# A change to a kernel

A Trainium2 kernel in raw Bass. Each change is traced through the code before it is run; then its result is given, and at the end why.

## The inputs

From the reference program:

~~~python
D_MODEL = 1024
BATCH = 1
SEQ = 512
DEPTH = 2
CTX_LEN = 256
GRID_W = 64
FOURIER_WIDTH = D_MODEL // 4
N_FOURIER_HEADS = 4
FOURIER_HEAD_DIM = FOURIER_WIDTH // N_FOURIER_HEADS
V_HEAD_DIM = 64
QK_NOPE_DIM = 64
QK_ROPE_DIM = 32
QK_HEAD_DIM = QK_NOPE_DIM + QK_ROPE_DIM
N_MLA_HEADS = (D_MODEL - FOURIER_WIDTH) // V_HEAD_DIM
MLA_WIDTH = N_MLA_HEADS * V_HEAD_DIM
Q_LORA_RANK = 384
KV_LORA_RANK = 128
MIX_WIDTH = FOURIER_WIDTH + MLA_WIDTH
IN_PROJ_WIDTH = FOURIER_WIDTH + Q_LORA_RANK + KV_LORA_RANK + QK_ROPE_DIM
D_FF = 2816
CONV_WIDTH = 3
ROPE_THETA = 10000.0
NORM_EPS = 1e-6
Q_BLOCK = 128
SOFTMAX_SCALE = QK_HEAD_DIM ** -0.5
N_MOD = 6
A_HEADS = 4
A_DK = 128
A_DV = 128
CONV_K = 4
B_HEADS = 4
B_DK = 128
B_DV = 128
CHUNK = 64
C_HEADS = 16
C_KV_HEADS = 4
C_GROUP = C_HEADS // C_KV_HEADS
C_HD = 64
WINDOW = 128
D_FF_2 = 4 * D_MODEL
PLE_DIM = 256
EPS = 1e-6
N_EVEN = (DEPTH + 1) // 2
N_ODD = DEPTH // 2
A_QK = A_HEADS * A_DK
A_V = A_HEADS * A_DV
def setup_inputs(seed=0):
    out = dict(first_inputs(seed))
    for name, value in second_inputs(seed + 1).items():
        if name != "x":
            out[name + "_2"] = value
    return out
def setup_inputs(seed=0):
    import zlib
    import numpy as np
    out = dict(_drawn_inputs(seed))
    spreads = {}
    factors = {'g_mix': 8.0,
     'b_fourier': 6.483,
     'g_q_a': 8.0,
     'g_kv_a': 8.0,
     'g_ffn': 4.046,
     'b_dw': 4.325,
     'i_bias_b_2': 200.0,
     'sinks_c_2': 2.7}
    for name, (base, spread) in spreads.items():
        noise = np.random.default_rng([zlib.crc32(name.encode()), seed]).standard_normal(out[name].shape)
        drawn = base * np.exp(spread * noise) if base else spread * noise
        out[name] = __import__('jax').numpy.asarray(drawn.astype(out[name].dtype))
    for name, factor in factors.items():
        out[name] = (out[name] * factor).astype(out[name].dtype)
    return out
~~~

## The kernel

This version passes the check below. Parts that the changes do not touch are left out, as marked.

~~~python
from contextlib import ExitStack, contextmanager
import numpy as np
import concourse.bass as bass
from concourse import mybir
from concourse.alu_op_type import AluOpType as ALU
ACT = mybir.ActivationFunctionType
F32 = mybir.dt.float32
I32 = mybir.dt.int32
AX = mybir.AxisListType.X
ds = bass.ds
P = 128
D = 1024
KT = D // P
NL, NC = 512, 256
# ... lines 15 to 24 left out
CHUNK = 64
# ... lines 26 to 33 left out
WSLOTS = 3
# ... lines 35 to 40 left out
    at, n = {}, 0
# ... lines 42 to 52 left out
        at[name] = n
        n += cols
    return at, n
COL, NV = vector_columns()
def shape_constants():
    parts = {}
# ... lines 59 to 65 left out
    parts["cos1"] = np.tile(np.cos(ang), (8, 1))
    parts["sin1"] = np.tile(np.concatenate([-np.sin(ang), np.sin(ang)]), (4, 1))
# ... lines 68 to 107 left out
    at, n = {}, 0
    for name, a in parts.items():
        at[name] = (n, a.shape[1])
        n += a.shape[1]
    return at, np.concatenate([np.asarray(a, np.float32) for a in parts.values()], 1)
# ... lines 113 to 120 left out
    for l, first in enumerate(([("projA", 16), ("projB", 16), ("outAB", 8)], [("qkv", 12), ("outC", 8)])):
# ... lines 122 to 134 left out
def tiles(a):
# ... lines 136 to 144 left out
    def up(self):
        assert self.base <= self.lane.raised < self.base + self.n
        self.lane.raised += 1
        return self.lane.sem, self.step
    def at(self, k):
        assert 0 < k <= self.n
        return self.lane.sem, self.step * (self.base + k)
class Tiles:
    def __init__(self, hi, lo):
        self.hi, self.lo = hi, lo
    def high(self, k):
        return self.hi.at(k + 1)
    def __call__(self, k):
        return self.lo.at(k + 1)
LANES = {"pe": 24, "act": 32, "dve": 42, "pool": 8, "dma": 10, "ada": 8}
class Core:
# ... lines 161 to 169 left out
        self.WHI = sb("WHI", WSLOTS * UN, dt=F32R)
        self.WLO = sb("WLO", WSLOTS * UN, dt=F32R)
        self.VEC = sb("VEC", NV)
        self.MOD = sb("MOD", DEPTH * NMOD * KT * 2)
        self.ONES = sb("ONES", P)
        self.ID = sb("ID", P)
        self.RS = sb("RS", W)
# ... lines 177 to 179 left out
        self.RC = sb("RC", 16)
# ... lines 181 to 185 left out
        self.PS = stack.enter_context(nc.psum_tensor("PS", [P, 8 * 512], F32))
# ... lines 187 to 190 left out
        self.units_done = sem("units_done")
        self.pos = self.fetched = self.hi_made = self.lo_made = 0
        self.bank_free = {}
# ... lines 194 to 197 left out
    def mark(self, engine, n=1):
        lanes = self.lanes[engine]
        self.turn[engine] += 1
        return Mark(lanes[self.turn[engine] % len(lanes)], n, 16 if engine in ("dma", "ada") else 1)
# ... lines 202 to 211 left out
    def room(self, n, dt=F32):
# ... lines 213 to 226 left out
        self.high = None
# ... lines 228 to 231 left out
    def bank(self, b, n=512, lo=0, p0=0, p1=P):
        return self.PS[p0:p1, 512 * b + lo:512 * b + lo + n]
    def x(self, k, lo=0, n=NL):
        return self.X[:, k * self.stride + lo:k * self.stride + lo + n]
    def h(self, k, lo=0, n=NL):
        return self.H[:, k * self.stride + lo:k * self.stride + lo + n]
    def ht(self, j, lo=0, n=NL):
# ... lines 239 to 244 left out
    def vec(self, name, j=0, n=1):
        a = COL[name] + j
        return self.VEC[:, a:a + n]
    def a(self, lo, n, p0=0, p1=P):
# ... lines 249 to 268 left out
def split_hi(c, act, upto):
    while c.hi_made < min(upto, len(c.order)):
# ... lines 271 to 273 left out
        if p >= WSLOTS:
            act.wait_ge(c.units_done, p - WSLOTS + 1)
        act.activation(c.WHI[:, w:w + UN], c.RING[:, r:r + UN], ACT.Copy).then_inc(c.w_hi, 1)
        c.hi_made += 1
def split_lo(c, dve, upto):
    while c.lo_made < min(upto, len(c.order)):
# ... lines 280 to 282 left out
        dve.tensor_tensor(c.WLO[:, w:w + UN], c.RING[:, r:r + UN], c.WHI[:, w:w + UN].bitcast(F32), ALU.subtract).then_inc(c.w_lo, 1)
# ... lines 284 to 286 left out
MIXED = 5
def accumulator(c, p, n, slots=3):
    if n <= NL:
        return [(c.bank(banks_of(p, n, slots)[0], n), 0, n)]
    first, second = banks_of(p, n, slots)
    return [(c.bank(first), 0, NL), (c.bank(second, n - NL), NL, n - NL)]
def banks_of(p, n, slots):
    if slots == MIXED:
        return [4 + p % 2] if n <= NL else [2 * (p % 2), 2 * (p % 2) + 1]
# ... lines 296 to 302 stand in the diff
    cols = lambda j: width(j) if width else n
    ks = order or list(range(kt))
    block = c.stage()
    @block.tensor
    def _(pe):
        def begin(j):
            p = pos + j
            for b in banks_of(p, cols(j), slots):
                for token in c.bank_free.get(b, ()):
                    pe.wait_ge(*token)
                c.bank_free[b] = [free(j)]
            pe.wait_ge(c.w_lo, p + 1)
        def products(j, k, which=range(3)):
# ... lines 316 to 322 stand in the diff
            if k == ks[-1] and z == 2:
                mm.then_inc(c.units_done, 1)
# ... lines 325 to 339 stand in the diff
                weave(pe, k)
            if after <= k < after + third:
                if k == after:
                    begin(group)
                products(group, k - after)
            if tick is not None and k % 2:
                tick(pe, 2)
        for j in range(group, count):
            if fill is not None:
                fill(pe, j)
            first = third if j == group else 0
# ... lines 351 to 356 stand in the diff
    def turns(eng, take, split, then):
        if before is not None:
            before(eng)
        split(c, eng, pos + WSLOTS)
        for j in range(count):
            if tick is not None and j != 1:
                tick(eng, KT)
            if soon is not None and eng is c.nc.vector:
                soon(eng, j)
            eng.wait_ge(c.units_done, pos + j + 1)
            if take is not None:
                take(eng, j, accumulator(c, pos + j, cols(j), slots))
# ... lines 369 to 373 left out
    def _(act):
        turns(act, scalar, split_hi, scalar2)
    @block.vector
    def _(dve):
        turns(dve, vector, split_lo, vector2)
    @block.sync
    def _(sp):
        if early is not None:
            early(sp)
        for j in range(count):
            fetch(c, sp, args, min(pos + j + 2 + WSLOTS, last + SLOTS))
            if supply is not None:
                supply(sp, j)
    assert c.lo_made + SLOTS >= c.fetched
    c.pos += count
class AdaSet:
    def __init__(self, c, args, ring, rows, l, s, bank, slots):
        self.c, self.ring, self.rows, self.l, self.s, self.bank = c, ring, rows, l, s, bank
        self.source = args["w_ada"]
        self.slots = slots
        self.landed = [c.mark("ada", 2) for _ in range(KT)]
        self.summed = c.mark("pe", KT)
        self.copied = c.mark("act")
        self.turned = c.mark("pe")
        self.done = c.mark("dve", 2)
    def fetch(self, sp, k, emptied=None):
        if emptied is not None:
            sp.wait_ge(*emptied)
        for g in range(2):
            sp.dma_start(self.ring[self.slots[k]][g],
                         self.source[(self.l * 6 + 2 * self.s + g) * KT + k]).then_inc(*self.landed[k].up())
    def step(self, pe, k):
        c = self.c
        if k == 0:
            for token in c.bank_free.get(self.bank, ()):
                pe.wait_ge(*token)
# ... lines 410 to 424 left out
    def add(self, dve):
        c = self.c
        dve.wait_ge(*self.turned.at(1))
        sums = c.bank(self.bank).rearrange("p (q j t) -> p j q t", q=4, j=4)
        bias = c.vec(f"b_ada{self.l}", 16 * self.s, 16).rearrange("p (j q a) -> p j q a", j=4, a=1)
# ... lines 430 to 436 left out
class Squares:
    def __init__(self, c, nk, n, size, gain=None, room=None):
        self.c, self.nk, self.n, self.size, self.gain, self.room = c, nk, n, size, gain, room
        self.total = c.RS[:, 0:n] if room is None else room[:, 0:n]
        self.at = NC if room is None else NC + 8
        self.squared = c.mark("act", nk)
        self.added = c.mark("dve", nk - 2)
        self.summed = c.mark("pe")
# ... lines 445 to 449 left out
    def square(self, act, k, source, ready, bias=None):
# ... lines 451 to 459 left out
    def add(self, dve, k):
# ... lines 461 to 463 left out
        total = self.total
        dve.tensor_tensor(total, total, self.place(k), ALU.add).then_inc(*self.added.up())
    def sums(self, pe, fill=None):
        if not self.made:
            self.totals(pe)
            if fill is not None:
                fill()
            self.last(pe)
        return self.summed.at(1)
    def totals(self, pe, fresh=True):
        c = self.c
        self.made = True
        for token in c.bank_free.get(7, ()):
            pe.wait_ge(*token)
        pe.wait_ge(*self.added.at(self.nk - 2))
        for t in range(self.n // P):
            pe.matmul(c.bank(7, 1, self.at + t), self.total[:, t * P:(t + 1) * P], c.ONES[:, 0:1], start=(fresh and t == 0), stop=False,
                      skip_group_check=True)
    def last(self, pe):
        c = self.c
        pe.wait_ge(*self.squared.at(self.nk))
        for t in range(self.n // P):
            mm = pe.matmul(c.bank(7, 1, self.at + t), self.place(self.nk - 1)[:, t * P:(t + 1) * P], c.ONES[:, 0:1], start=False,
                           stop=True, skip_group_check=True)
        mm.then_inc(*self.summed.up())
class TwoSquares:
    def __init__(self, first, second):
        self.first, self.second = first, second
        self.n, self.nk = first.n, first.nk
# ... lines 493 to 498 left out
class LateSquares:
    def __init__(self, c, nk, n, size):
        self.c, self.nk, self.n, self.size = c, nk, n, size
# ... lines 502 to 504 left out
    def square(self, act, k, source, ready, bias=None):
# ... lines 506 to 508 left out
        act.activation(self.c.sq(k, self.n), source, ACT.Square).then_inc(*self.squared.up())
    def sum_tile(self, pe, k):
        c = self.c
        if k == 0:
            for token in c.bank_free.get(7, ()):
                pe.wait_ge(*token)
# ... lines 515 to 520 left out
    def sums(self, pe):
        for k in range(self.given, self.nk):
            self.sum_tile(pe, k)
        return self.added.at(self.nk)
class MeanSquare:
    def __init__(self, c, squares):
        self.c, self.squares = c, squares
        self.taken = c.mark("dve", 2)
    def make(self):
        c = self.c
        summed = []
        block = c.stage()
        @block.tensor
        def _(pe):
            summed.append(self.squares.sums(pe))
            c.bank_free[7] = [self.taken.at(1)]
        @block.vector
        def _(dve):
            m = c.RC[:, 4:8]
            dve.wait_ge(*summed[0])
# ... lines 541 to 547 stand in the diff
    floored = c.mark("dve") if mean is not None else None
    n = squares.n
# ... lines 550 to 579 stand in the diff
            embedding.copy(act, 0)
        if mean is not None:
            act.wait_ge(*floored.at(1))
            act.activation(c.RC[:, 0:nt], c.RC[:, 0:nt], ACT.Sqrt).then_inc(*sqrt.up())
        else:
            act.wait_ge(*summed[0])
            act.activation(c.RC[:, 0:nt], c.bank(7, nt, NC), ACT.Sqrt, bias=c.EPSC[:, 0:1],
                           scale=1.0 / squares.size).then_inc(*sqrt.up())
        if ahead:
            split_hi(c, act, c.pos + WSLOTS)
    @block.vector
    def _(dve):
        if mean is not None:
            dve.wait_ge(*mean.taken.at(2))
            dve.wait_ge(*summed[0])
            dve.scalar_tensor_tensor(c.RC[:, 0:nt], c.bank(7, nt, NC), 1.0 / squares.size, c.RC[:, 4:4 + nt], ALU.mult,
                                     ALU.add).then_inc(*floored.up())
        dve.wait_ge(*sqrt.at(1))
        dve.reciprocal(c.RC[:, 8:8 + nt], c.RC[:, 0:nt]).then_inc(*rec.up())
        if ahead:
            split_lo(c, dve, c.pos + WSLOTS)
    return spread
def two_roots(c, squares, over):
    mean, sqrt, rec, spread = c.mark("dve", 3), c.mark("act"), c.mark("dve"), c.mark("pe", 2)
    summed = []
    block = c.stage()
    def idle_products(pe, count):
        b = banks_of(c.pos + 1, squares.n, 3)[0]
        for token in c.bank_free.get(b, ()):
            pe.wait_ge(*token)
        for _ in range(count):
            pe.matmul(c.bank(b, P), c.ONES[:], c.ID[:], start=True, stop=True)
    @block.tensor
    def _(pe):
# ... lines 614 to 621 left out
        for token in c.bank_free.get(6, ()):
            pe.wait_ge(*token)
        pe.wait_ge(*rec.at(1))
        for b in (6, 7):
# ... lines 626 to 628 left out
            mm.then_inc(*spread.up())
        c.bank_free[6] = c.bank_free[7] = [over]
    @block.scalar
    def _(act):
        act.wait_ge(*mean.at(3))
        act.activation(c.RC[:, 0:8], c.RC[:, 0:8], ACT.Sqrt).then_inc(*sqrt.up())
    @block.vector
    def _(dve):
        both, own = c.RC[:, 0:4], c.RC[:, 4:8]
        dve.wait_ge(*summed[0])
        dve.wait_ge(*summed[1])
        dve.tensor_scalar(own, c.bank(7, 4, NC), 1.0 / D, EPS, ALU.mult, ALU.add).then_inc(*mean.up())
        dve.wait_ge(*mean.at(1))
        dve.tensor_scalar(both, own, EPS, None, ALU.mult).then_inc(*mean.up())
        dve.wait_ge(*mean.at(2))
        dve.scalar_tensor_tensor(both, c.bank(7, 4, NC + 8), 1.0 / D, both, ALU.mult, ALU.add).then_inc(*mean.up())
        dve.wait_ge(*sqrt.at(1))
        dve.reciprocal(c.RC[:, 8:16], c.RC[:, 0:8]).then_inc(*rec.up())
# ... lines 647 to 664 stand in the diff
                o = xh[:, k * xw + a:k * xw + a + m]
                if shift is None:
                    ins = act.activation(o, place(k, a, m), ACT.Copy)
                else:
                    ins = act.activation(o, place(k, a, m), ACT.Identity, bias=shift(k, q))
            ins.then_inc(*hi.up())
    @block.vector
    def _(dve):
        def scale(k):
            if k >= 3:
                dve.wait_ge(*lo.at(k - 2))
            for q, a, m in parts:
                ins = dve.scalar_tensor_tensor(place(k, a, m), c.x(k, a, m), gain(k, q), root_of(c, a, m), ALU.mult, ALU.mult)
            ins.then_inc(*scaled.up())
        if prep is not None:
            prep(dve)
        dve.wait_ge(*spread.at(1))
        scale(0)
        for k in range(nk):
            if k + 1 < nk:
                scale(k + 1)
            dve.wait_ge(*hi.at(k + 1))
            for q, a, m in parts:
                o = slice(k * xw + a, k * xw + a + m)
                if shift is None:
                    ins = dve.tensor_tensor(xl[:, o], place(k, a, m), xh[:, o].bitcast(F32), ALU.subtract)
# ... lines 691 to 696 stand in the diff
    nq = len(conds(squares.n))
    def prep(dve):
        if made is not None:
            dve.wait_ge(*made)
        for q in range(2):
            o = l * 2 * NMOD * KT + 2 * (part + 1) * KT + q
            dve.scalar_tensor_tensor(c.AV[:, q * KT:(q + 1) * KT], c.MOD[:, o:o + 2 * KT - 1:2], 1.0, c.vec(g, 0, KT),
                                     ALU.add, ALU.mult).then_inc(*gains.up())
        dve.wait_ge(*gains.at(2))
    return normalize(c, squares, lambda k, q: c.AV[:, q * KT + k:q * KT + k + 1], xp,
                     shift=lambda k, q: mod(c, l, part, k, q), prep=prep)
def pieces(c, source, xp, n, nk=KT):
    xh, xl, xw = xp
    hi, lo = c.mark("act", nk), c.mark("dve", nk)
    block = c.stage()
    @block.scalar
    def _(act):
        for k in range(nk):
            act.activation(xh[:, k * xw:k * xw + n], source(k, 0, n), ACT.Copy).then_inc(*hi.up())
    @block.vector
    def _(dve):
        for k in range(nk):
            dve.wait_ge(*hi.at(k + 1))
            q = slice(k * xw, k * xw + n)
            dve.tensor_tensor(xl[:, q], source(k, 0, n), xh[:, q].bitcast(F32), ALU.subtract).then_inc(*lo.up())
    return Tiles(hi, lo)
class Residual:
    def __init__(self, c, l, part, n, squares):
        self.c, self.l, self.part, self.n, self.squares = c, l, part, n, squares
        self.done = c.mark("dve", KT)
# ... lines 727 to 730 left out
        for q, (a, lo, m) in enumerate(acc):
# ... lines 732 to 737 left out
    def soon(self, dve, j):
        if self.squares is not None and j >= 2:
            self.squares.add(dve, j - 1)
def const(args, name, p=P):
    o, n = CAT[name]
    return args["consts"][0:p, o:o + n]
def ffn_up(c, args, l, n, xp, hidden, p0, m, ready, emptied, hooks):
    hh, hl, hw = hidden
    parts = conds(n)
# ... lines 747 to 749 left out
    gate, product, hi, lo_done = c.mark("act", m), c.mark("dve", m), c.mark("act", m), c.mark("dve", m)
# ... lines 751 to 756 left out
        for a, lo, w in acc:
# ... lines 758 to 775 left out
        for a, lo, w in acc:
# ... lines 777 to 780 left out
        for a, lo, w in acc:
# ... lines 782 to 789 left out
    def vector2(dve, j):
        i = j // 2
        if j % 2:
            dve.wait_ge(*hi.at(i + 1))
            q = slice(i * hw, i * hw + n)
            dve.tensor_tensor(hl[:, q], sg(i, 0, n), hh[:, q].bitcast(F32), ALU.subtract).then_inc(*lo_done.up())
        hooks.vector2(dve, j)
    linear(c, args, xp, KT, 2 * m, n, ready, lambda j: right.at(j + 1), scalar, vector, scalar2, vector2, fill=hooks.fill,
           supply=hooks.supply, early=hooks.early)
    return Tiles(hi, lo_done)
class Hooks:
    def __init__(self, sets, turn, count, first):
        self.sets, self.base, self.count, self.first = sets, turn, count, first
    def at(self, j, kinds):
        t = self.base + j - 3
        i, k = t // 10, t % 10
        return (self.sets[i], k) if 0 <= t and i < len(self.sets) and k in kinds else (None, 0)
# ... lines 807 to 817 left out
    def vector2(self, dve, j):
        ada, k = self.at(j, (9,)) if j >= 2 else (None, 0)
        if ada is not None:
            ada.add(dve)
    def supply(self, sp, j):
# ... lines 823 to 829 left out
    def early(self, sp):
# ... lines 831 to 835 left out
def ffn1(c, args, l, n, ready, xp, squares):
    with c.pair(n) as hidden, ExitStack() as stack:
# ... lines 838 to 842 left out
        else:
            room = stack.enter_context(c.room(3 * NL))
            squares = TwoSquares(squares, Squares(c, KT, n, D, gain=lambda k: c.vec("g_final", k), room=room))
        full = lambda k: (c.units_done, c.pos)
        first = c.pos + 2
# ... lines 848 to 878 left out
class TileNorm:
    def __init__(self, c, tiles_of, n, size, gain, factor, eps, at):
        self.c, self.tiles_of, self.n, self.size, self.gain = c, tiles_of, n, size, gain
        self.scale, self.eps, self.at = 1.0 / (size * factor * factor), eps, at
        nk = self.nk = len(tiles_of)
        self.squared, self.added = c.mark("act", nk), c.mark("pe", nk)
        self.sqrt, self.rec, self.spread, self.done = c.mark("act"), c.mark("dve"), c.mark("pe"), c.mark("dve", nk)
    def square(self, act, k, ready, emptied=None):
# ... lines 887 to 900 left out
    def root(self, act):
        nt = self.n // P
        act.wait_ge(*self.added.at(self.nk))
        act.activation(self.c.RC[:, 0:nt], self.c.bank(7, nt, NC), ACT.Sqrt, bias=self.eps, scale=self.scale).then_inc(*self.sqrt.up())
    def invert(self, dve):
        nt = self.n // P
# ... lines 907 to 910 left out
        for token in c.bank_free.get(6, ()):
# ... lines 912 to 917 left out
        c.bank_free[6] = c.bank_free[7] = [self.done.at(self.nk)]
# ... lines 919 to 925 left out
def in_proj(c, args, l, ready, xp, sets, qnorm, knorm):
    pr = A1["PROJ"]
    nq = W if l == 0 else NL
    done = c.mark("act", 7)
# ... lines 930 to 934 left out
        for a, lo, n in acc:
# ... lines 936 to 967 left out
    def vector2(dve, j):
        if j == 2:
            knorm.invert(dve)
        if j == 3:
            knorm.apply(dve)
        if j == 5:
            qnorm.invert(dve)
        if j == 6 and sets:
            sets[0].add(dve)
    def supply(sp, j):
# ... lines 978 to 982 left out
    linear(c, args, xp, KT, 7, W, ready, lambda j: done.at(j + 1), scalar, None, scalar2, vector2, width=width, fill=fill,
           supply=supply, slots=2 if l == 0 else MIXED, ahead=False)
    if sets:
        block = c.stage()
        @block.tensor
        def _(pe):
            sets[1].step(pe, 15 % KT)
            sets[1].turn(pe)
        @block.scalar
        def _(act):
            sets[1].copy(act)
        @block.vector
        def _(dve):
            sets[1].add(dve)
# ... lines 997 to 1001 left out
def mix_heads(c, args, l, proj_done, qnorm, knorm, xp, qh, kh, early, ada_done):
# ... lines 1003 to 1011 left out
    xh, xl, xw = xp
    steps = [(2 * p + z, i, 0 if i < 4 else NL, W if i < 4 else NC) for p in range(6) for i in range(tiles_q) for z in range(2)]
# ... lines 1014 to 1023 left out
    summed, v_out_a, v_out_d = c.mark("pe", 6), c.mark("act", 3), c.mark("dve", 3)
# ... lines 1025 to 1032 left out
    mixed, four = c.mark("pe", 2), c.mark("act", 2)
    scores, neg, probs, sums, normed = c.mark("pe", n_steps), c.mark("dve", n_steps), c.mark("act", n_steps), c.mark("dve", n_steps), c.mark("pool", n_steps)
    turned, pt_a, pt_v = c.mark("pe", n_steps), c.mark("act", n_steps), c.mark("dve", n_steps)
    o, o_out = c.mark("pe", n_steps // 2), c.mark("act", 6 * (1 + (l == 0)))
    hi, lo_out = c.mark("act", KT), c.mark("dve", KT)
    parts = 1 + (l == 0)
    NEG, SUM, REC = st, st + 72, st + 144
    first = (0, W, 2 * W)[c.pos % WSLOTS]
# ... lines 1041 to 1061 left out
    block = c.stage()
# ... lines 1063 to 1154 left out
        pe.matmul(c.bank(7, NL, p1=DROPE), c.a(A1["SWAP"], DROPE, 0, DROPE), c.a(pr + 6 * W, NL, 0, DROPE),
                  start=True, stop=True).then_inc(*swapped.up())
# ... lines 1157 to 1368 left out
        dve.tensor_tensor(t1, c.bank(7, NL, p1=DROPE), c.a(A1["SIN"], NL, 0, DROPE), ALU.mult).then_inc(*turned_k.up())
# ... lines 1370 to 1417 left out
    def _(pool):
        for kind, j in items:
            if kind == "score":
                n = steps[j][3]
                pool.wait_ge(*sums.at(j + 1))
                x = probs_at(j, 0, n)
                pool.tensor_scalar(x, x, c.a(REC + j % 8, 1), 1.0, ALU.mult, ALU.mult).then_inc(*normed.up())
# ... lines 1425 to 1448 left out
def chain_ab(c, args, xp, ready, made, stream, xo):
# ... lines 1450 to 1467 left out
    both = lambda j: c.a(SPARE + 2 * j * NL, 2 * NL, 0, NH2)
    small = lambda lo, n: c.a(o["SMALL"] + lo, n, 0, NH2)
    bias = lambda j: c.VEC[0:NH2, COL["rowb"] + j:COL["rowb"] + j + 1]
# ... lines 1471 to 1475 left out
    root = lambda j, n=16: c.a(o["ROOT"] + 16 * j, n)
# ... lines 1477 to 1500 left out
    mixed = lambda k: tile("OA", k) if k < 4 else tile("QB", k - 4)
# ... lines 1502 to 1574 left out
        last = lambda r: by_chunk(row4(r))[:, :, CHUNK - 1:CHUNK]
# ... lines 1576 to 1623 left out
        squared, summed = marks[0], marks[1]
# ... lines 1625 to 1681 left out
        def product(i):
            lv, h = LEVELS[i]
            b = 2 + i % 2
            own(pe, (b,), y_out.at(i + 1))
            pe.wait_ge(*bt.at(4 + i + 1))
            pe.wait_ge(*(t0.at(h + 1) if lv == 1 else t_new.at(i - 3)))
            for n in range(NCH):
                mm = pe.matmul(small_bank(b, n), cell("BT", i % 2, n), cell("T", h, n), start=True, stop=True)
            mm.then_inc(*y.up())
# ... lines 1691 to 1856 left out
        act.activation(root(0), c.bank(7, 16), ACT.Sqrt, scale=1.0, bias=c.EPSC[:, 0:1]).then_inc(*stat["K"][2].up())
# ... lines 1858 to 1892 left out
        act.activation(root(4), c.bank(7, 16), ACT.Sqrt, scale=1.0 / P, bias=c.EPSC[:, 0:1]).then_inc(*a_stat[2].up())
# ... lines 1894 to 1931 left out
        act.activation(root(2), c.bank(7, 16), ACT.Sqrt, scale=float(P), bias=c.EPSC[:, 2:3]).then_inc(*stat["Q"][2].up())
# ... lines 1933 to 1938 left out
    def apply(dve, marks, name, h, b, gain=None, times=None, done=None):
# ... lines 1940 to 2109 left out
    block = c.stage()
    @block.sync
    def _(sp):
        sp.wait_ge(c.units_done, c.pos)
        lv, causal = CAT["lv0"][0], CAT["causal"][0]
        for p in range(2):
            q = slice(p * CHUNK, p * CHUNK + CHUNK)
            sp.dma_start(c.a(o["MASK"], CHUNK, q.start, q.stop),
                         args["consts"][q, causal + q.start:causal + q.stop]).then_inc(*loaded.up())
            sp.dma_start(c.a(o["LV"], 6 * CHUNK, q.start, q.stop).rearrange("p (l c) -> p l c", c=CHUNK),
                         args["consts"][q, lv:lv + 6 * P].rearrange("p (l c) -> p l c", c=P)[:, :, q]).then_inc(*loaded.up())
# ... lines 2121 to 2140 left out
    def tick(eng, n=1):
        name = "pe" if eng is c.nc.tensor else "act" if eng is c.nc.scalar else "dve"
        for _ in range(n):
            advance(name, eng)
    def supply(sp, j):
# ... lines 2146 to 2149 left out
    linear(c, args, xp, KT, len(AB_UNITS), NL, ready, free, scalar, vector, scalar2, vector2, supply=supply, tick=tick, slots=2)
    @block.tensor
    def _(pe):
        while advance("pe", pe):
            pass
    @block.scalar
    def _(act):
        while advance("act", act):
            pass
    @block.vector
    def _(dve):
        while advance("dve", dve):
            pass
# ... lines 2163 to 2171 left out
        ready, made, stream = final_norms(c, squares, xp)
        done = chain_ab(c, args, xp, ready, made, stream, xo)
        squares = mix_out(c, args, xo, lambda k: done.at(OUT_ORDER.index(k) + 1), c.h, order=OUT_ORDER)
    c.high = None
    return squares
C_UNITS = (8, 9, 10, 11) + tuple(range(8))
# ... lines 2178 to 2185 left out
def place_c(j):
    o = A3
    return o["Q"] + j * NL if j < 8 else o["K"] + (j - 8) * (NL + P) + P if j < 10 else o["VT"] + (j - 10) * NL
class Steps:
# ... lines 2190 to 2194 left out
    def until(self, name, tick):
        while self.clock[name] < tick:
# ... lines 2197 to 2202 left out
        return more
    def finish(self, name, eng):
        while self.advance(name, eng):
            pass
    def tick(self, eng, n=1):
# ... lines 2208 to 2214 stand in the diff
    c1 = 6.28125
    c2 = float(np.float32(np.floor((two_pi - c1) * 2 ** 21) / 2 ** 21))
    c3 = float(two_pi - c1 - c2)
    magic = float(1.5 * 2 ** 23)
    NK = 8 * P
    MAX, NEG, SUM, SINK, REC = range(5)
    sink_of = [h for g in range(2) for j in range(4) for h in (8 * g + j, 8 * g + 4 + j)]
    place = lambda i: c.a(place_c(8 + i if i < 2 else i - 2), NL)
# ... lines 2223 to 2231 left out
    put = c.mark("act", 12)
    swapped, sined, cosined, roped = c.mark("pe", 10), c.mark("dve", 10), c.mark("pool", 10), c.mark("dve", 10)
    v_turned, v_put = c.mark("pe", 2), c.mark("dve", 2)
    scores, masked, top, neg = c.mark("pe", 8), c.mark("dve", 16), c.mark("dve", 16), c.mark("dve", 16)
    sink, probs, summed, rec = c.mark("act", 16), c.mark("act", 16), c.mark("dve", 16), c.mark("dve", 16)
    normed, turned, pt_a, pt_v = c.mark("pool", 16), c.mark("pe", 16), c.mark("act", 16), c.mark("dve", 16)
# ... lines 2238 to 2244 stand in the diff
                pe.wait_ge(*token)
            c.bank_free[b] = list(tokens)
    def swap(pe, i):
        own(pe, (2,), sined.at(i + 1))
        pe.wait_ge(*put.at(i + 1 if i < 2 else i + 3))
        if i == 0:
            pe.wait_ge(*loaded.at(3))
        pe.matmul(c.bank(2), partner, place(i), start=True, stop=True).then_inc(*swapped.up())
# ... lines 2253 to 2283 left out
    def pe_chain(pe):
# ... lines 2285 to 2287 left out
        for i in range(2):
            yield from steps.until("pe", 26 + 4 * i)
            own(pe, (3,), v_put.at(i + 1))
            pe.wait_ge(*put.at(3 + i))
# ... lines 2292 to 2312 left out
        act.activation(col(SINK, a), col(NEG, a), ACT.Exp, bias=c.vec("sink", sink_of[a])).then_inc(*sink.up())
# ... lines 2314 to 2371 left out
    def dve_chain(dve):
# ... lines 2373 to 2393 left out
        dve.tensor_scalar(sin, sin, c.vec("sign"), None, ALU.mult).then_inc(*tables.up())
# ... lines 2395 to 2403 left out
        for t in range(10):
# ... lines 2405 to 2410 left out
            if t >= 2:
                dve.wait_ge(*high.at(t - 1))
                q = slice((t - 2) * NL, (t - 1) * NL)
                dve.tensor_tensor(xl[:, q], c.bank(3), xh[:, q].bitcast(F32), ALU.subtract).then_inc(*low.up())
# ... lines 2415 to 2428 left out
    steps = Steps(c, pe=pe_chain, act=act_chain, dve=dve_chain)
    block = c.stage()
    @block.sync
    def _(sp):
        sp.wait_ge(c.w_lo, c.pos)
        for dst, src in ((partner, const(args, "swap32")), (c.a(o["MASK"], NK), const(args, "window")),
                         (tmp(0).bitcast(I32), args["positions"])):
            sp.dma_start(dst, src).then_inc(*loaded.up())
    @block.gpsimd
    def _(pool):
        for i in range(11):
            if i < 10:
                pool.wait_ge(*put.at(i + 1 if i < 2 else i + 3))
# ... lines 2442 to 2444 left out
                    pool.wait_ge(*roped.at(i - 1))
                pool.tensor_tensor(own_part(i), place(i), cos, ALU.mult).then_inc(*cosined.up())
            for a in (2 * i - 6, 2 * i - 5) if i >= 3 else ():
                pool.wait_ge(*rec.at(a + 1))
# ... lines 2449 to 2458 stand in the diff
        with c.room(2 * KT * NL, F32R) as heads:
# ... lines 2460 to 2467 stand in the diff
def block1(c, args):
    squares = Squares(c, KT, W, D)
    for l in range(DEPTH):
        n = W if l == 0 else NL
        early = c.mark("dma", 5)
        c.border = A1["HIGH"]
        with c.room(A1["HIGH"]) as c.low:
            with c.pair(W) as xp, ExitStack() as rooms:
                sets = []
                if l == 0:
                    ring, rows = rooms.enter_context(c.room(2 * ADA_STEPS * UN)), rooms.enter_context(c.room(512))
                    sets = begin(c, args, squares, ring, rows[:], early)
                else:
                    block = c.stage()
                    @block.sync
                    def _(sp):
                        sp.wait_ge(c.units_done, c.pos)
                        load_early(c, args, l, sp, early)
# ... lines 2486 to 2495 left out
        squares = Squares(c, KT, n, D)
# ... lines 2497 to 2506 left out
def begin(c, args, squares, room, rows, early):
# ... lines 2508 to 2513 left out
    block = c.stage()
    @block.sync
    def _(sp):
        sp.dma_start(c.VEC[:], args["vecs"]).then_inc(*loaded.up())
        sp.dma_start(c.ID[:], const(args, "ident")).then_inc(*loaded.up())
# ... lines 2519 to 2533 left out
    def _(dve):
        dve.memset(c.SC[:], 0.0).then_inc(*zero.up())
        dve.memset(c.ONES[:], 1.0).then_inc(*ones.up())
        dve.memset(c.EPSC[:, 0:1], EPS).then_inc(*ones.up())
        dve.memset(c.EPSC[:, 1:2], EPS / (SCALE1 * SCALE1)).then_inc(*ones.up())
        dve.memset(c.EPSC[:, 2:3], P * EPS).then_inc(*ones.up())
        for k in range(1, KT - 1):
            squares.add(dve, k)
        split_lo(c, dve, WSLOTS)
        sets[0].add(dve)
    @block.scalar
    def _(act):
        act.wait_ge(*loaded.at(2))
        act.wait_ge(*ones.at(4))
        act.wait_ge(*zero.at(1))
        act.activation(c.SC[:].rearrange("p (k a) -> p k a", a=32)[:, :, 0:2],
                       c.vec("c", 0, 2 * KT).rearrange("p (k a) -> p k a", a=2), ACT.Silu).then_inc(*silu.up())
        for k in range(KT):
            squares.square(act, k, c.x(k, 0, W), x_loaded[k // 4].at(1))
        split_hi(c, act, WSLOTS)
        sets[0].copy(act)
    @block.tensor
    def _(pe):
        pe.wait_ge(*silu.at(1))
        pe.wait_ge(*ones.at(4))
        for k in range(KT):
            sets[0].step(pe, k)
            if k == KT - 3:
                squares.sums(pe)
        sets[0].turn(pe)
    return sets
FINAL_ORDER = (5, 6, 7, 0, 1, 2, 3, 4)
def final_norms(c, squares, xp):
    gains, made = c.mark("dve"), c.mark("dve", KT)
    spread = []
    def prep(dve):
# ... lines 2570 to 2575 left out
    def _(dve):
        split_lo(c, dve, c.pos + WSLOTS)
# ... lines 2578 to 2584 left out
def mix_out(c, args, xp, ready, dst, bias=None, steps=None, order=None):
# ... lines 2586 to 2595 left out
    def soon(dve, j):
        if j >= 2:
            squares.add(dve, j - 1)
    weave, rest, slots = None, None, 3
    if steps is not None:
        slots = 2
        def weave(pe, k):
# ... lines 2603 to 2606 left out
        def rest(eng):
# ... lines 2608 to 2613 left out
    linear(c, args, xp, KT, KT, NL, ready, lambda j: done.at(j + 1), scalar, None, scalar2, before=rest, weave=weave,
           slots=slots, order=order, soon=soon)
    return squares
def add_normed(c, squares, gain, dst, xp, mean=None, up=None, embedding=None):
    scaled, added = c.mark("dve", KT), c.mark("dve", KT)
    hi, lo = c.mark("act", KT), c.mark("dve", KT)
    spread = root(c, squares, scaled.at(KT), mean, True, embedding)
    block = c.stage()
    xh, xl, xw = xp
    @block.vector
    def _(dve):
        def scale(k):
# ... lines 2626 to 2643 left out
    def _(act):
        for k in range(KT):
            act.wait_ge(*added.at(k + 1))
            act.activation(xh[:, k * xw:k * xw + NL], c.x(k), ACT.Copy,
                           scale=1.0 if up is None else c.vec(up, k)).then_inc(*hi.up())
            if embedding is not None and k != 2:
                embedding.copy(act, k + 1 if k < 2 else k)
    return Tiles(hi, lo)
class Embedding:
# ... lines 2653 to 2657 left out
    def product(self, pe, m):
# ... lines 2659 to 2672 left out
def ffn2(c, args, l, squares, mixed, last):
    with c.pair(NL) as xp, c.pair(NL) as hidden, c.room(4 * NL) as room, c.room(2 * D) as wp, c.room(2 * NL) as pl, \
# ... lines 2675 to 2680 left out
        mean = MeanSquare(c, inside)
# ... lines 2682 to 2684 left out
        def _(sp):
            sp.wait_ge(c.units_done, c.pos)
            sp.dma_start(wp[:], args["wple"][l]).then_inc(*loaded.up())
            sp.dma_start(pl[:], args["ple"][l]).then_inc(*loaded.up())
        full = lambda k: (c.units_done, c.pos)
        lo_x = ready
        for p, m in ffn_parts(32):
            relu, made, hi, lo = c.mark("act", m), c.mark("dve", m), c.mark("act", m), c.mark("dve", m)
# ... lines 2693 to 2695 left out
            def scalar(act, j, acc):
                if j >= 4:
                    act.wait_ge(*lo.at(j - 3))
                act.activation(re(j), acc[0][0], ACT.Relu).then_inc(*relu.up())
            def vector(dve, j, acc):
                dve.wait_ge(*relu.at(j + 1))
                dve.tensor_tensor(re(j), acc[0][0], re(j), ALU.mult).then_inc(*made.up())
            def scalar2(act, j):
                act.wait_ge(*made.at(j + 1))
                if j == 0:
                    act.wait_ge(c.units_done, emptied)
                act.activation(hh[:, j * hw:j * hw + NL], re(j), ACT.Copy).then_inc(*hi.up())
                if p == 0 and j < KT:
                    inside.square(act, j, c.x(j), lo_x(KT - 1))
            def vector2(dve, j):
                dve.wait_ge(*hi.at(j + 1))
                q = slice(j * hw, j * hw + NL)
                dve.tensor_tensor(hl[:, q], re(j), hh[:, q].bitcast(F32), ALU.subtract).then_inc(*lo.up())
                if p == 0 and 2 <= j < KT:
                    inside.add(dve, j - 1)
# ... lines 2716 to 2727 left out
            def add(dve, j):
                if squares is not None and j >= 2:
                    squares.add(dve, j - 1)
            linear(c, args, hidden, m, KT, NL, Tiles(hi, lo), lambda j: done.at(j + 1), None, take, square, soon=add)
            if p == 0:
# ... lines 2733 to 2743 stand in the diff
            embedding.product(pe, k + 3)
    def scalar(act, j, acc):
        if j >= 2:
            act.wait_ge(*done.at(j - 1))
        act.activation(sg(j), acc[0][0], ACT.Sigmoid).then_inc(*sig.up())
    def vector(dve, j, acc):
        dve.wait_ge(*sig.at(j + 1))
        dve.wait_ge(*embedding.copied.at(j + 1))
        dve.tensor_tensor(sg(j), sg(j), embedding.e(j), ALU.mult).then_inc(*prod.up())
        dve.wait_ge(*prod.at(j + 1))
        dve.tensor_tensor(c.x(j), c.x(j), sg(j), ALU.add).then_inc(*done.up())
# ... lines 2755 to 2760 stand in the diff
    def supply(sp, j):
        if last:
            sp.wait_ge(*done.at(j + 1))
# ... lines 2764 to 2775 stand in the diff
    for name, n in stages():
        first[name] = at
        at += n
    out = []
    for name, n in stages():
        if name == "projA":
            out += [-1 if kind == "gates" else first["proj" + kind] + t for kind, t in AB_UNITS]
        elif name != "projB":
            out += [first[name] + t for t in (IN_UNITS if name in ("in0", "in1") else C_UNITS if name == "qkv" else range(n))]
# ... lines 2785 to 2793 left out
def lay_out(x, c, ctx, c_ctx, w_ada, b_ada, g_mix, w_in, w_fourier, b_fourier, g_q_a, w_q_b, g_kv_a, w_kv_b, w_out,
# ... lines 2795 to 2800 left out
    def put(name, v):
# ... lines 2802 to 2827 left out
    put("inv_freq", np.tile(INV32, 4))
# ... lines 2829 to 2880 left out
~~~

## The check

Each version is built for the chip and then run in the instruction-level simulator with its race detector on. The run must end, and the outputs must be finite and agree with the reference within bounds. A version can fail by a data race, a semaphore race, a deadlock, NaN or inf, wrong values, a read of memory that it has not written, or a refusal by the build. The simulator fills memory that was never written with NaN and refuses most reads of bytes that still belong to an earlier tile. The race detector takes semaphore waits and drains, with what follows from them, as order. Queue order serves between TensorE's matmuls and transposes, except in the row-tile case below; on another engine it does not order a compute instruction's write after an earlier compute instruction's read, whatever the distance. It also counts as data races, when nothing orders them, two engines on one PSUM bank and 32-partition quadrant, reads included; two matmuls from different row tiles of one tiling mode into one bank and quadrant; and two Pool instructions in which different Q7 cores both read or both write the same 16 partitions, the cores being counted from each operand's start partition. A wait on an engine's compute instruction covers its earlier compute instructions. Most reads of SBUF or PSUM bytes last written under another tensor's name are refused, padding included.

## Change 1, to the kernel above

~~~diff
--- before.py
+++ after.py
@@ -296,7 +296,7 @@
     return [p % (2 if slots == 2 else 4)] if n <= NL else [2 * (p % slots), 2 * (p % slots) + 1]
 def linear(c, args, x, kt, count, n, ready, free, scalar=None, vector=None, scalar2=None, vector2=None, width=None,
            group=2, fill=None, before=None, supply=None, weave=None, slots=3, tick=None, third=0, order=None,
-           early=None, ahead=True, soon=None, after=1):
+           early=None, ahead=True, soon=None, after=1, raw=None):
     xh, xl, xw = x
     pos = c.pos
     last = pos + (count + WSLOTS if ahead else count)
@@ -316,7 +316,8 @@
             p = pos + j
             w = slice((p % WSLOTS) * UN + k * P, (p % WSLOTS) * UN + k * P + P)
             for z in which:
-                wt, xt = ((c.WHI, xh), (c.WLO, xh), (c.WHI, xl))[z]
+                h, l = raw[0:2] if raw is not None and j < group else (xh, xl)
+                wt, xt = ((c.WHI, h), (c.WLO, h), (c.WHI, l))[z]
                 for acc, lo, q in accumulator(c, p, cols(j), slots):
                     mm = pe.matmul(acc, wt[:, w], xt[:, k * xw + lo:k * xw + lo + q],
                                    start=(k == ks[0] and z == 0), stop=(k == ks[-1] and z == 2))
@@ -325,15 +326,16 @@
         for j in range(group):
             begin(j)
         for k in ks:
-            if isinstance(ready, Tiles):
-                pe.wait_ge(*ready.high(k))
+            first = raw[2] if raw is not None else ready
+            if isinstance(first, Tiles):
+                pe.wait_ge(*first.high(k))
                 for j in range(group):
                     products(j, k, range(2))
-                pe.wait_ge(*ready(k))
+                pe.wait_ge(*first(k))
                 for j in range(group):
                     products(j, k, range(2, 3))
             else:
-                pe.wait_ge(*ready(k))
+                pe.wait_ge(*first(k))
                 for j in range(group):
                     products(j, k)
             if weave is not None:
@@ -351,6 +353,8 @@
             if not first:
                 begin(j)
             for k in ks[first:]:
+                if raw is not None and j == group:
+                    pe.wait_ge(*ready(k))
                 products(j, k)
                 if tick is not None and k % 2:
                     tick(pe, 2)
@@ -541,7 +545,7 @@
             dve.tensor_scalar(m, c.bank(7, 4, NC), 1.0 / D, EPS, ALU.mult, ALU.add).then_inc(*self.taken.up())
             dve.wait_ge(*self.taken.at(1))
             dve.scalar_tensor_tensor(m, m, EPS, m, ALU.mult, ALU.mult).then_inc(*self.taken.up())
-def root(c, squares, over, mean=None, ahead=False, embedding=None, gap=4):
+def root(c, squares, over, mean=None, ahead=False, embedding=None, gap=4, parts=None):
     if isinstance(squares, TwoSquares):
         return two_roots(c, squares, over)
     sqrt, rec, spread = c.mark("act"), c.mark("dve"), c.mark("pe")
@@ -550,30 +554,45 @@
     nt = n // P
     summed = []
     block = c.stage()
-    @block.tensor
-    def _(pe):
-        b = banks_of(c.pos + 1, n, 3)[0]
-        for token in c.bank_free.get(b, ()):
-            pe.wait_ge(*token)
-        def idle_products(count):
-            for _ in range(count):
-                pe.matmul(c.bank(b, P), c.ONES[:], c.ID[:], start=True, stop=True)
-        summed.append(squares.sums(pe, lambda: embedding.product(pe, 0) if embedding is not None else idle_products(gap)))
-        idle_products(4)
+    def total(pe):
+        squares.totals(pe)
+        squares.last(pe)
+    def spread_out(pe):
         for token in c.bank_free.get(6, ()):
             pe.wait_ge(*token)
         pe.wait_ge(*rec.at(1))
         for t in range(nt):
-            out = c.bank(6, P, t * P) if t < 4 else c.bank(7, P, (t - 4) * P)
-            mm = pe.matmul(out, c.RC[:, 8 + t:9 + t].broadcast_to([P, P]), c.ID[:], start=True, stop=True)
+            mm = pe.matmul(c.bank(6, P, t * P), c.RC[:, 8 + t:9 + t].broadcast_to([P, P]), c.ID[:], start=True, stop=True)
         mm.then_inc(*spread.up())
-        if embedding is None:
-            idle_products(8)
-        else:
-            embedding.product(pe, 1)
-            embedding.product(pe, 2)
-        c.bank_free[6] = [over]
-        c.bank_free[7] = [over] if nt > 4 else [sqrt.at(1)]
+        c.bank_free[6], c.bank_free[7] = [over], [sqrt.at(1)]
+    if parts is None:
+        @block.tensor
+        def _(pe):
+            b = banks_of(c.pos + 1, n, 3)[0]
+            for token in c.bank_free.get(b, ()):
+                pe.wait_ge(*token)
+            def idle_products(count):
+                for _ in range(count):
+                    pe.matmul(c.bank(b, P), c.ONES[:], c.ID[:], start=True, stop=True)
+            summed.append(squares.sums(pe, lambda: embedding.product(pe, 0) if embedding is not None else idle_products(gap)))
+            idle_products(4)
+            for token in c.bank_free.get(6, ()):
+                pe.wait_ge(*token)
+            pe.wait_ge(*rec.at(1))
+            for t in range(nt):
+                out = c.bank(6, P, t * P) if t < 4 else c.bank(7, P, (t - 4) * P)
+                mm = pe.matmul(out, c.RC[:, 8 + t:9 + t].broadcast_to([P, P]), c.ID[:], start=True, stop=True)
+            mm.then_inc(*spread.up())
+            if embedding is None:
+                idle_products(8)
+            else:
+                embedding.product(pe, 1)
+                embedding.product(pe, 2)
+            c.bank_free[6] = [over]
+            c.bank_free[7] = [over] if nt > 4 else [sqrt.at(1)]
+    else:
+        summed.append(squares.summed.at(1))
+        parts += [total, spread_out]
     @block.scalar
     def _(act):
         if embedding is not None:
@@ -647,18 +666,21 @@
     return spread
 def root_of(c, lo, n):
     return c.bank(6, n) if lo == 0 else c.bank(7, n)
-def normalize(c, squares, gain, xp, shift=None, keep=None, prep=None, over=None, keep_spread=None, gap=4):
+def normalize(c, squares, gain, xp, shift=None, keep=None, prep=None, over=None, keep_spread=None, gap=4, pe_parts=None, between=None, rooted=None):
     n, nk = squares.n, squares.nk
     parts = conds(n)
     scaled, hi, lo = c.mark("dve", nk), c.mark("act", nk), c.mark("dve", nk)
     xh, xl, xw = xp
-    spread = root(c, squares, over or scaled.at(nk), gap=gap)
+    spread = root(c, squares, over or scaled.at(nk), ahead=pe_parts is not None, gap=gap, parts=pe_parts)
     if keep_spread is not None:
         keep_spread.append(spread)
     block = c.stage()
     place = keep or (lambda k, a, m: c.ht(k % 3, a, m))
     @block.scalar
     def _(act):
+        if rooted is not None:
+            act.wait_ge(*spread.at(1))
+            act.activation(c.RS[:, 0:n], c.bank(6), ACT.Copy).then_inc(*rooted.up())
         for k in range(nk):
             act.wait_ge(*scaled.at(k + 1))
             for q, a, m in parts:
@@ -691,6 +713,8 @@
                 else:
                     ins = dve.scalar_tensor_tensor(xl[:, o], place(k, a, m), shift(k, q), xh[:, o].bitcast(F32), ALU.add, ALU.subtract)
             ins.then_inc(*lo.up())
+            if between is not None:
+                between(dve, k)
     return Tiles(hi, lo)
 def modulated(c, l, g, part, squares, xp, made):
     gains = c.mark("dve", 2)
@@ -2208,7 +2232,7 @@
         name = [e for e in self.programs if self.engines[e] is eng][0]
         for _ in range(n):
             self.advance(name, eng)
-def chain_c(c, args, xp, ready, xh, xl):
+def chain_c(c, args, xp, ready, xh, xl, raw, evened, parts):
     o = A3
     scale = float(HD2 ** -0.5)
     two_pi = 2 * np.pi
@@ -2238,7 +2262,16 @@
     values, high, low = c.mark("pe", 8), c.mark("act", 8), c.mark("dve", 8)
     def scalar(act, j, acc):
         u = C_UNITS[j]
-        act.activation(c.a(place_c(u), NL), acc[0][0], ACT.Identity, bias=c.vec("b_qkv", u)).then_inc(*put.up())
+        source = acc[0][0]
+        if j < 2:
+            act.wait_ge(*evened.at(j + 1))
+            source = c.a(place_c(u), NL)
+        act.activation(c.a(place_c(u), NL), source, ACT.Identity, bias=c.vec("b_qkv", u)).then_inc(*put.up())
+    def roots(pe, k):
+        if k == 1:
+            parts[0](pe)
+        if k == 4:
+            parts[1](pe)
     def own(pe, banks, *tokens):
         for b in banks:
             for token in c.bank_free.get(b, ()):
@@ -2449,10 +2482,11 @@
                 for j in range(4):
                     ins = pool.tensor_scalar(s(a, j * 256, 256), s(a, j * 256, 256), col(REC, a, j, 1), 1.0, ALU.mult, ALU.mult)
                 ins.then_inc(*normed.up())
-    linear(c, args, xp, KT, 12, NL, ready, lambda j: put.at(j + 1), scalar, tick=steps.tick, slots=2)
+    linear(c, args, xp, KT, 12, NL, ready, lambda j: evened.at(j + 1) if j < 2 else put.at(j + 1), scalar, tick=steps.tick, slots=2,
+           raw=raw, weave=roots)
     return Tiles(high, low), steps
 FFN2_EMB = 2 * KT * NL * 2 + 4 * NL + 2 * D + 2 * NL
-def mixer_c(c, args, squares):
+def mixer_c(c, args, squares, tiles):
     with c.room(FFN2_EMB), c.room(KT * NL) as sums:
         y = lambda k: sums[:, k * NL:(k + 1) * NL]
     with c.pair(NL) as xp:
@@ -2460,8 +2494,16 @@
             xl, xh = heads[:, 0:KT * NL], heads[:, KT * NL:2 * KT * NL]
         with c.room(A3["END"]) as c.high:
             c.border = 0
-            ready = normalize(c, squares, lambda k, q: c.vec("gain10", k), xp, gap=9)
-            done, steps = chain_c(c, args, xp, ready, xh, xl)
+            evened, rooted, parts = c.mark("dve", 2), c.mark("act"), []
+            def even(dve, k):
+                if k == 4:
+                    dve.wait_ge(*rooted.at(1))
+                    for j in range(2):
+                        dve.wait_ge(c.units_done, c.pos + j + 1)
+                        dve.tensor_tensor(c.a(place_c(C_UNITS[j]), NL), accumulator(c, c.pos + j, NL, 2)[0][0], c.RS[:, 0:NL],
+                                          ALU.mult).then_inc(*evened.up())
+            ready = normalize(c, squares, lambda k, q: c.vec("gain10", k), xp, pe_parts=parts, between=even, rooted=rooted)
+            done, steps = chain_c(c, args, xp, ready, xh, xl, tiles, evened, parts)
             squares = mix_out(c, args, (xh, xl, NL), done, y, "b_o", steps)
     c.high = None
     return squares, y
@@ -2733,11 +2775,12 @@
                 mean.make()
         embedding = Embedding(c, wp, pl, emb, loaded)
         ready = add_normed(c, squares, f"gain{l}3", y, xp, mean=mean, embedding=embedding)
-        return gated_embedding(c, args, xp, ready, embedding, room, last)
-def gated_embedding(c, args, xp, ready, embedding, room, last):
+        return gated_embedding(c, args, xp, ready, embedding, room, last, None if last else hidden)
+def gated_embedding(c, args, xp, ready, embedding, room, last, ahead):
     sig, prod, done = c.mark("act", KT), c.mark("dve", KT), c.mark("dve", KT)
     stored = c.mark("dma", KT) if last else None
     squares = None if last else Squares(c, KT, NL, D)
+    hi, lo = c.mark("act", KT), c.mark("dve", KT)
     sg = lambda j: room[:, (j % 2) * NL:(j % 2 + 1) * NL]
     def rest(pe, k):
         if k + 3 < KT:
@@ -2755,6 +2798,14 @@
     def scalar2(act, j):
         if squares is not None:
             squares.square(act, j, c.x(j), done.at(j + 1))
+        if ahead is not None:
+            act.activation(ahead[0][:, j * NL:(j + 1) * NL], c.x(j), ACT.Copy, scale=c.vec("gain10", j)).then_inc(*hi.up())
+    def vector2(dve, j):
+        if ahead is not None:
+            q = slice(j * NL, (j + 1) * NL)
+            dve.wait_ge(*hi.at(j + 1))
+            dve.scalar_tensor_tensor(ahead[1][:, q], c.x(j), c.vec("gain10", j), ahead[0][:, q].bitcast(F32), ALU.mult,
+                                     ALU.subtract).then_inc(*lo.up())
     def soon(dve, j):
         if squares is not None and j >= 2:
             squares.add(dve, j - 1)
@@ -2764,12 +2815,12 @@
             sp.dma_start(args["out_dram"][:, j * NL:(j + 1) * NL], c.x(j)).then_inc(*stored.up())
             if j == KT - 1:
                 sp.wait_ge(*stored.at(KT))
-    linear(c, args, xp, KT, KT, NL, ready, lambda j: sig.at(j + 1), scalar, vector, scalar2, weave=rest, supply=supply, soon=soon)
-    return squares
+    linear(c, args, xp, KT, KT, NL, ready, lambda j: sig.at(j + 1), scalar, vector, scalar2, vector2, weave=rest, supply=supply, soon=soon)
+    return squares, ahead and (ahead[0], ahead[1], Tiles(hi, lo))
 def block2(c, args, squares):
     squares = mixer_ab(c, args, squares)
-    squares = ffn2(c, args, 0, squares, c.h, False)
-    squares, mixed = mixer_c(c, args, squares)
+    squares, tiles = ffn2(c, args, 0, squares, c.h, False)
+    squares, mixed = mixer_c(c, args, squares, tiles)
     ffn2(c, args, 1, squares, mixed, True)
 def in_order():
     first, at = {}, 0
~~~

### Trace

1. Hunks in order.
- `linear` gains `raw`; units `j < group` read `raw[0:2]`, the first k-loop waits on `raw[2]`, unit `j == group` waits on `ready(k)`.
- `root` gains `parts`: the PE work becomes closures `total` (bank 7) and `spread_out` (bank 6, sets `bank_free[6]`, `bank_free[7]`).
- `normalize` gains `pe_parts`, `between`, `rooted`; `ahead` is true with parts; ScalarE copies bank 6 into `c.RS`.
- `chain_c`: `scalar` for j<2 waits on `evened` and reads SBUF in place; `roots` weaves the parts at k=1 and k=4; `free(j)` is `evened` for j<2.
- `mixer_c`: marks `evened`, `rooted`; `even` multiplies accumulator banks by `c.RS`.
- `gated_embedding`: writes x·gain10 as hi/lo into `hidden`; new marks `hi`, `lo`; returns them.
- `block2` passes `tiles` on.

2. The new producers in `gated_embedding`. `scalar2` first calls `squares.square(act, j, c.x(j), done.at(j + 1))`, whose body is left out but is handed the token for the VectorE write of `c.x(j)`. The new copy follows it on the same queue, and `ahead` is set exactly when `squares` is (`last` false). `vector2` waits `hi.at(j + 1)` before reading `ahead[0]`. Could the writes hit `hidden` while the last down-projection still reads it? The copy for j=0 follows `eng.wait_ge(c.units_done, pos + j + 1)`, a later TensorE unit, which covers the earlier matmuls. VectorE has the same wait in `turns`, so that question closes.

3. Lifetime of `hidden`. `raw` is read after `ffn2`'s `with` exits. In `mixer_c`, `c.pair(NL) as xp` is the first pair, as in `ffn2`. The bodies of `room` and `pair` and lines 2460 to 2461 are left out, so overlap of `heads` or `c.high` with `hidden` cannot be formed.

4. Cycle check on the PE queue. With `slots=2`, NL=512, `banks_of` gives `p % 2`: units 0 and 1 take banks 0 and 1.
- `begin(0)`, `begin(1)` wait `c.w_lo` ≥ pos+1, pos+2. The splits in this `linear`'s `turns` now sit behind the normalize code, which needs `spread`. `ahead=pe_parts is not None` makes `root` issue `split_hi`/`split_lo` up to `c.pos + WSLOTS`, after the Sqrt and after the reciprocal.
- Those come after `summed`, which needs PE k=1, which needs `begin`. Is that a cycle? The previous `linear` splits ahead in lines 369 to 373, left out; `last = pos + (count + WSLOTS if ahead else count)` shows it fetches that far. The printed lines show no cycle.
- k=1: `total` waits `added.at(nk - 2)` and `squared.at(nk)`, both from `gated_embedding` (`soon` adds 1..6, six increments, nk−2=6). It raises `summed`.
- ScalarE Sqrt, VectorE reciprocal, `rec`; k=4: `spread_out` waits `rec.at(1)`, raises `spread`.
- k=7 ends units 0 and 1: `units_done` reaches pos+2. `even` at VectorE k=4 needs only that and `rooted`.
- `third=0`, so unit 2 begins in the second loop: `begin(2)` waits `evened.at(1)` from `bank_free`, then `ready(k)` for k=0..7. `lo` 1..8 needs no later PE work. No deadlock follows from these lines.

5. Mark counts. `evened` has n=2 and is raised for j=0,1 once, at k=4. `rooted` is raised once. `summed.at(1)` is taken before `up()` is traced, and `at` only checks `0 < k <= self.n`. With `last` true, `hi` and `lo` are made and never raised. Lane sharing is decided in `Mark` lines left out.

6. Write into `c.RS`. `squares.total` is `c.RS[:, 0:n]`, read by `totals` on TensorE. ScalarE's `act.activation(c.RS[:, 0:n], c.bank(6), ACT.Copy)` follows `act.wait_ge(*spread.at(1))`, and `spread` rides on a matmul later than `totals`. The write is ordered after those reads. `even` reads `c.RS` after `dve.wait_ge(*rooted.at(1))`.

7. Readers of bank 6 after `spread`. There are now two.
- ScalarE: `act.wait_ge(*spread.at(1))`, then the copy reading `c.bank(6)`, 512 columns, partitions 0 to 127.
- VectorE: `dve.wait_ge(*spread.at(1))`, then `scale(0)`, whose `scalar_tensor_tensor` reads `root_of(c, a, m)`. For `lo == 0` that is `c.bank(6, n)`, the same bank on all four quadrants.
Is either ordered against the other? VectorE's waits before `scale(0)`: `prep` is None here, so only `spread`. `scale(1)` at k=0 has no wait, since `k >= 3` is false. ScalarE has waited on nothing from VectorE later than the step before its Sqrt; its first wait on `scaled.at(1)` comes after the copy.

8. Where `rooted` first reaches VectorE. ScalarE raises `hi` 1 on an activation later than the copy, and VectorE waits `hi.at(1)` after issuing `scale(0)` and `scale(1)`. So `scale(2)` onward are ordered after the copy. `scale(0)` and `scale(1)` are not: both engines are released by the same increment, and `dve.wait_ge(*rooted.at(1))` comes only at k=4. The Trainium skill, page "PSUM — Partial Sum Buffer", states that a ScalarE read and a VectorE read of one bank and quadrant at once raise a collision, and the check counts two engines on one bank and quadrant as a data race, reads included. This pair is a data race, with no ordering on any schedule.

9. The `even` product. It has one PSUM input (bank 0 or 1) and one SBUF input, which is legal on VectorE. The bank is read after `units_done` ≥ pos+j+1 and is reused by `begin(j+2)` only after `evened.at(j + 1)`. ScalarE no longer reads those banks for j<2. Its in-place activation waits `evened.at(j + 1)`. The values agree in form: W·(x·gain) times the per-column root equals the normalized product, and the bias is added afterwards.

10. Bank 7 and later users of bank 6. `total` writes bank 7 columns 256 to 259; Sqrt reads after `summed`; `bank_free[7] = [sqrt.at(1)]`. `bank_free[6] = [over]` is `scaled.at(8)`; `scale(7)` follows the wait on `hi.at(6)`, hence the copy, so later writers of bank 6 are covered. `start=True` at t=0 clears bits of bank 7 only, leaving the open groups in banks 0 and 1 alone.

11. Weighing. The printed lines show no build refusal and no cycle. The reads of `hidden` after its scope begin earlier in time, but their deciding lines are left out and carry no verdict. The unordered ScalarE and VectorE reads of bank 6 in steps 7 and 8 are certain on every schedule and arise right after `spread` in `mixer_c`. The forecast is a data race on PSUM bank 6.

Verdict before the run: it fails with a data race (chance of passing: 6 in 100).

### Result

The version failed with a data race.

~~~text
PsumBankConflict: PSUM bank conflict (core 0): Activation READ(PS) and the earlier DVE READ(PS) both use PSUM bank 6, partitions 0-31, and nothing orders them: the earlier instruction is DVE instruction #1900 and engine Activation is only synchronized with DVE instructions through #1897.
Prior Instruction I-23824 : DVE TensorScalarPtr out=[dt.float32@X_set+4608:[[6144, 128], [1, 512]]] in=[dt.float32@H_set+512:[[6144, 128], [1, 512]], dt.float32@VEC_set+549:[[675, 128], [1, 1]], dt.float32@PS_set+3072:[[4096, 128], [1, 512]]] op0=AluOpType.mult reverse0=False op1=AluOpType.mult reverse1=False apply_transpose=False is_tensor_scalar_addr=False is_scalar_tensor_tensor=True is_tensor_tensor_scan=False negate_second_output=False  update:S[dve_lane5]++1
Current Instruction I-23803 : ACT Activation wait:S[pe_lane21]>=10 out=[dt.float32@RS_set:[[768, 128], [1, 512]]] in=[dt.float32@PS_set+3072:[[4096, 128], [1, 512]], 0, 1, 0] func=ActivationFunctionType.Copy  update:S[act_lane21]++1
~~~

## Trying a fix

Steps 7 and 8 found it: DVE #1900 (I-23824, x tile 1 by bank 6 at PS+3072) is `scale(1)`; I-23803 is the `c.RS` copy, synchronized through #1897. VectorE must wait for `rooted` before `scale(0)`, which covers every root read.

~~~diff
--- before.py
+++ after.py
@@ -702,4 +702,6 @@
             prep(dve)
         dve.wait_ge(*spread.at(1))
+        if rooted is not None:
+            dve.wait_ge(*rooted.at(1))
         scale(0)
         for k in range(nk):
~~~

ScalarE raises `rooted` on the copy itself, so each VectorE read of bank 6 now follows it. The copy needs only `spread`, never `scaled`, so no cycle appears, and no count changes. The main risk is a second fault hidden so far: `hidden` is read after its scope ends, and the room placement is left out, so later writes into `c.high` could meet those reads. Chance of passing: 77 in 100.

The patched version passed the check.

The run confirms that waiting for `rooted` before `scale(0)` ends the conflict and that the check finds no second fault; the patched version was not run on a chip. It cures the fault and gives up the overlap of the copy with `scale(0)` and `scale(1)`. The wait for `rooted` in `even` is now redundant. Reading the message's VectorE instruction as `scale(1)` rests on the left-out `c.stride`, so it is likely, not certain.

## Why change 1 failed

The deciding rule comes from the check: two engines on one PSUM bank and quadrant with no order between them are a data race, reads included. A shared wait on `spread` orders each engine after TensorE, not one after the other. Before the change these VectorE reads were safe because `normalize` had no ScalarE read of bank 6.

A chip would be harmed too if the two reads overlap in time (not run): the Trainium skill, page "PSUM — Partial Sum Buffer", states that overlapping ScalarE and VectorE reads of one bank and quadrant raise `PSUM_COLLISION` and mostly return wrong data.

The trace in hindsight. The forecast was right; steps 7 and 8 decided it. Step 3 calls lines 2460 to 2461 left out, but they are printed in the diff (`xl, xh = heads[:, 0:KT * NL], heads[:, KT * NL:2 * KT * NL]` and `with c.room(A3["END"]) as c.high:`); the overlap stayed open because the bodies of `room` and `pair` and the layout `A3` are left out. Step 7 says that ScalarE had waited on nothing from VectorE later than the step before its Sqrt, but `spread` follows `pe.wait_ge(*rec.at(1))`, so the copy is ordered after the reciprocal too; `scale(0)` comes later still, so the race stands. Steps 2, 3, 4 and 5 rested on left-out lines: the body of `square`, `room` and `pair`, the look-ahead splits in `turns`, and `Mark`. The patched version adds only one VectorE wait, so in the simulator it settles those doubts: the reads of `hidden` after its scope were accepted, no cycle formed over `c.w_lo`, and the unraised `hi` and `lo` marks did no harm.

To carry over. When a change adds a read or a write of a PSUM bank, list every access to that bank and quadrant by the other engines, reads included, and check that a wait orders each pair, directly or through other engines. Two engines waiting on the same producer semaphore are not ordered against each other by those waits alone.
